# A change to a kernel

A Trainium2 kernel in raw Bass. Each change is traced through the code before it is run; then its result is given, and at the end why.

## The inputs

From the reference program:

~~~python
D_MODEL = 1024
BATCH = 1
SEQ = 512
DEPTH = 1
DEC_BATCH = 8
DEC_SEQ = 4
PAST_LEN = 1024
PAGE_SIZE = 128
NSA_HEADS = 8
NSA_KV = 2
HEAD_DIM = 64
NSA_GROUP = NSA_HEADS // NSA_KV
NSA_W = NSA_HEADS * HEAD_DIM
CMP_STRIDE = 16
CMP_LEN = 2 * CMP_STRIDE
CMP_HID = 128
SEL_BLK = 64
SEL_TOPK = 16
WINDOW = 512
Q_BLOCK = 64
ROPE_THETA = 500000.0
ROPE_DIM = HEAD_DIM // 4
HG_HEADS = 4
HG_DK = 128
HG_DV = 128
HG_W = HG_HEADS * HG_DV
HG_CHUNK = 32
MIX_W = NSA_W + HG_W
MEM_LEN = 256
CA_HEADS = 4
CA_HD = D_MODEL // CA_HEADS
FFN_HID = -(-8 * D_MODEL // (3 * 256)) * 256
IN_SIZES = [NSA_W, 3 * NSA_HEADS] + [NSA_KV * HEAD_DIM] * 6 + [HG_W] * 4
N_IN = sum(IN_SIZES)
EPS = 1e-6
FORCE_SCORE = 1e4
NEG = -1e30
kernel_name = "hymba_nsa_hgrn2_decoder_step"
~~~

The reference program's inputs, by name, type and shape:

~~~text
x_prompt: float32 [1, 512, 1024]
x_sample: float32 [8, 4, 1024]
cache_cmp_k: float32 [1, 80, 128, 2, 64]
cache_cmp_v: float32 [1, 80, 128, 2, 64]
cache_sel_k: float32 [1, 80, 128, 2, 64]
cache_sel_v: float32 [1, 80, 128, 2, 64]
cache_win_k: float32 [1, 8, 512, 2, 64]
cache_win_v: float32 [1, 8, 512, 2, 64]
state_hgrn: float32 [1, 8, 4, 128, 128]
cache_mem_k: float32 [1, 8, 256, 4, 256]
cache_mem_v: float32 [1, 8, 256, 4, 256]
page_table: int32 [8, 8]
mem_prompt: float32 [1, 256, 1024]
norm_mix: float32 [1, 1024]
w_in: float32 [1, 1024, 3352]
cmp_pe_k: float32 [1, 32, 64]
cmp_w1_k: float32 [1, 2048, 128]
cmp_w2_k: float32 [1, 128, 64]
cmp_pe_v: float32 [1, 32, 64]
cmp_w1_v: float32 [1, 2048, 128]
cmp_w2_v: float32 [1, 128, 64]
nsa_out_norm: float32 [1, 512]
hg_lb_logits: float32 [2, 512]
hg_out_norm: float32 [1, 512]
w_out: float32 [1, 1024, 1024]
norm_ca: float32 [1, 1024]
norm_mem: float32 [1, 1024]
ca_wq: float32 [1, 1024, 1024]
ca_wk: float32 [1, 1024, 1024]
ca_wv: float32 [1, 1024, 1024]
ca_wo: float32 [1, 1024, 1024]
norm_ffn: float32 [1, 1024]
ffn_w_gate: float32 [1, 1024, 2816]
ffn_w_up: float32 [1, 1024, 2816]
ffn_w_down: float32 [1, 2816, 1024]
final_norm: float32 [1024]
~~~

## The kernel

This version passes the check below. Parts that the changes do not touch are left out, as marked.

~~~python
from contextlib import ExitStack
import numpy as np
import concourse.bass as bass
from concourse import mybir
F32 = mybir.dt.float32
F32R = mybir.dt.float32r
I32 = mybir.dt.int32
ALU = mybir.AluOpType
ACT = mybir.ActivationFunctionType
AX = mybir.AxisListType.X
P = 128
DM = 1024
KT = DM // P
SEQ = 512
DB, DS = 8, 4
NSMP = DB * DS
TOK = SEQ + NSMP
HALF = TOK // 2
QT = SEQ // P
# ... lines 20 to 22 left out
NH, NG, HD = 8, 2, 64
NR = NH // NG
GW = NG * HD
# ... lines 26 to 28 left out
WIN = 512
CHID = 128
HH, HK = 4, 128
MEM = 256
# ... lines 33 to 37 left out
SCALE = HD ** -0.5
CSCALE = CD ** -0.5
CSEG = PAST // STR
NCB = CSEG - 1
PSEG = SEQ // STR
NPB = PSEG - 1
# ... lines 44 to 51 stand in the diff
    f = np.float32
    rows = np.arange(P)
    parts = {}
    parts["ident"] = np.eye(P)
    parts["causal"] = np.where(rows[None, :] <= rows[:, None], 0.0, NEG)
    t = np.arange(QT)[None, :, None] * P + rows[:, None, None]
# ... lines 58 to 84 left out
    parts["page_row"] = rows[:, None] % PROWS
    parts["bsel"] = (rows[:, None] // DS == np.arange(DB)[None, :])
    at, cols = {}, []
    n = 0
    for k, v in parts.items():
        at[k] = (n, v.shape[1])
# ... lines 91 to 96 stand in the diff
    def item(*n):
        ring.append(n)
    def chunk(*n):
        chunks.append(n)
    def used(*n):
        last[n] = len(ring) - 1
    def half(*n, key=None):
# ... lines 104 to 116 left out
    for c in ("cmp", "sel", "win", "gate", "q0", "q1"):
# ... lines 118 to 123 left out
        else:
            half(c, 0, key=(c, "p"))
        if c == "q0":
            item("gateT")
    for s in range(2):
        item("kT", s)
# ... lines 130 to 152 stand in the diff
            item("PTc", n // 8)
        item("PT", n)
        if n + 2 < len(heads):
            item("S", n + 2)
    for rd in range(2):
        item("sms", rd)
# ... lines 159 to 170 left out
        half(c, 1, key=(c, "s"))
# ... lines 172 to 217 left out
    for n in range(4):
        item("ffd", 2 * n)
        item("ffd", 2 * n + 1)
        for k in range(3):
            chunk("ffd", n, k)
            for m in range(2):
                half("ffd", n, k, m, key=("ffd", 2 * n + m) if k == 2 else None)
# ... lines 225 to 247 stand in the diff
        def sem(name):
            if name not in sems:
                sems[name] = ctx.enter_context(nc.semaphore(name))
            return sems[name]
        base = {}
        def sb(name, cols):
            base[name] = nc.sbuf_base
            return ctx.enter_context(nc.sbuf_tensor(name, [P, cols], F32))
        RS = [ctx.enter_context(nc.psum_tensor(f"ring{k}", [P, 1024], F32)) for k in range(3)]
        HOLD = ctx.enter_context(nc.psum_tensor("hold", [P, 1024], F32))
        psum_full = sem("psum_full")
        psum_free = [sem(f"psum_free{k}") for k in range(3)]
        hold_full, hold_free = sem("hold_full"), sem("hold_free")
        X = sb("x_res", KT * TOK)[:, :].rearrange("p (k t) -> p k t", k=KT)
        H = sb("h_norm", KT * TOK)[:, :].rearrange("p (k t) -> p k t", k=KT)
        MX = sb("mix", KT * TOK)[:, :].rearrange("p (k t) -> p k t", k=KT)
        W = sb("w_ring", WRING * WSLOT)[:, :].rearrange("p (s n) -> p s n", s=WRING)
        CST = sb("cst", sum(n for _, n in cat.values()))
        GV = sb("vectors", ROWV)
# ... lines 267 to 278 left out
        A = sb("arena", ARENA)
        top = {}
        def take(phase, n, first=None):
            at = top.get(phase, 0) if first is None else first
            top[phase] = at + n
            assert top[phase] <= ARENA, (phase, top[phase])
            return A[:, at:at + n]
# ... lines 286 to 290 left out
        qT = take("nsa", NR * TOK).rearrange("p (r t) -> p r t", r=NR)
        qrT = take("nsa", NR * TOK).rearrange("p (r t) -> p r t", r=NR)
        kT = take("nsa", 2 * TOK).rearrange("p (s t) -> p s t", s=2)
        vtok = take("nsa", 5 * 2 * GW).rearrange("p (t s d) -> p t s d", t=5, s=2)
        qbd = take("nsa", 512).rearrange("p (k n) -> p k n", k=2)
        gates = take("nsa", 5 * 24).rearrange("p (t n) -> p t n", t=5)
# ... lines 297 to 307 stand in the diff
        T0 = top["nsa"]
        qtok = take("nsa", 5 * NSAW, T0).rearrange("p (t n) -> p t n", t=5)
# ... lines 310 to 319 stand in the diff
        cS = take("nsa", 64)
        cPn = take("nsa", 64)
        sPT = take("nsa", 1024)
        mPT = take("nsa", 896)
        oacc = take("nsa", 384 + 128 + 64)
# ... lines 325 to 357 left out
        MNH, MNL = [rounded(n, base["arena"] + 4 * at, 2048).rearrange("p (k n) -> p k n", k=KT)
# ... lines 359 to 361 left out
        cb, smx, snm = small[:, 0:2], small[:, 2:6], small[:, 6:10]
# ... lines 363 to 373 left out
        def wsl(name):
            n = chunks[name]
            return W[:, n % WRING, :], wload[n % WRING], 16 * (n // WRING + 1)
        wload = [sem(f"weights_in{k}") for k in range(WRING)]
        rgather = [sem(f"raw_gathered{k}") for k in range(RAWS)]
# ... lines 379 to 384 stand in the diff
            n = raws[name]
            lst = list(raws)
            c = sum(gathered_tile(lst[m]) == gathered_tile(name) for m in range(n % RAWS, n + 1, RAWS))
            return (rgather if gathered_tile(name) else rload)[n % RAWS], 16 * c
        def raw_free(e, n):
            if n < RAWS:
# ... lines 391 to 426 left out
        class SplitsLo:
            def __init__(self, e, ops, first):
                self.e, self.ops, self.x = e, ops, first
            def upto(self, x):
                while self.x <= x:
                    w, kk, cols, _, _ = split_view(list(splits)[self.x])
# ... lines 433 to 438 left out
        def full(e, key):
            e.wait_ge(psum_full, ring[key] + 1)
        def evac(e, key):
            e.wait_ge(psum_free[ring[key] % 3], ring[key] // 3 + 1)
        def slot(key):
            return RS[ring[key] % 3]
        def freed(key):
            return psum_free[ring[key] % 3]
        block = ctx.enter_context(nc.Block())
        @block.tensor
        def _(pe):
            mm, tr = nc.tensor.matmul, nc.tensor.transpose
            def open_item(key):
                i = ring[key]
                if i >= 3:
                    pe.wait_ge(psum_free[i % 3], i // 3)
                return RS[i % 3]
            def open_hold(key):
                if hold[key]:
                    pe.wait_ge(hold_free, hold[key])
                return HOLD
# ... lines 460 to 564 left out
            def cmp_transpose(kv, n):
                s, c = raw_count(("c", kv, n))
                pe.wait_ge(s, c)
                raw = RAW[:, raws[("c", kv, n)] % RAWS, :]
                rows = P if n < 8 else SEQ // 8
                ps = open_item(("xk", kv, n))
                for j in range(8):
                    last = tr(ps[:, j * rows:(j + 1) * rows], raw[0:rows, j * GW:(j + 1) * GW],
                              ident[0:rows, 0:rows])
                    if j < 7:
# ... lines 575 to 601 stand in the diff
                        last = mm(o, w2[:, 0, :], h[:, :, g, :], start=True, stop=True)
                    else:
                        for b in range(cnt):
                            last = mm(ps[0:nb, b * GW + g * HD:b * GW + (g + 1) * HD], h[:, b, g, :], w2[:, 1, :],
                                      start=True, stop=True)
                last.then_inc(psum_full, 1)
            def compressed_scores():
                evac(pe, ("qT", 1, NR - 1))
                evac(pe, ("qT", 1, NR - 2))
                evac(pe, ("qT", 1, NR - 3))
                evac(pe, ("kvc", 0, 2))
                ps = open_item(("pcs",))
                for r in range(NR):
                    for i in range(QT):
                        for g in range(NG):
                            at = g * 512 + (r * QT + i) * NPB
                            last = mm(ps[:, at:at + NPB], qT[g * HD:(g + 1) * HD, r, i * P:(i + 1) * P],
# ... lines 619 to 646 stand in the diff
                    pe.wait_ge(sem("q0_copied"), 1)
                if r == 0 and i == 0:
                    pe.wait_ge(sem("q_padded"), g + 1)
                ps = open_item(("S", n))
                for s in range(2):
                    last = mm(ps[:, s * 512:s * 512 + (i + 1) * P], (qrT if g else qr0)[:, r, i * P:(i + 1) * P],
# ... lines 653 to 663 left out
            def weigh(n):
# ... lines 665 to 673 left out
                   start=True, stop=True)
                for s in range(2):
                    for k in range(i + 1):
                        at = (s * (i + 1) + k) * P
                        last = mm(o[:, 1 + s], PTb[:, n % 2, at:at + P], vtok[:, k, s, g * HD:(g + 1) * HD],
                                  start=(k == 0), stop=(k == i))
# ... lines 680 to 686 stand in the diff
                if n % 8 == 0:
                    ps = open_item(("PTc", i))
                    pe.wait_ge(sem("cmp_probs"), 1)
                    for hh in range(NH):
                        last = tr(ps[0:NPB, hh * P:(hh + 1) * P],
# ... lines 692 to 709 left out
            for rd in range(2):
# ... lines 711 to 720 left out
                mm(ps[:, 0:64], cst("gsum"), cPn, start=True, stop=True).then_inc(psum_full, 1)
                for kind, tiles, hk in (("sk", 8, "Ss"), ("wk", 4, "Sw")):
# ... lines 723 to 733 left out
                    last.then_inc(hold_full, 1)
# ... lines 735 to 750 left out
                for br, kind, tiles in ((1, "sv", 8), (2, "wv", 4)):
                    for b in range(4):
# ... lines 753 to 755 left out
                        rows = slice(32 * b, 32 * b + 32)
# ... lines 757 to 767 left out
                last.then_inc(hold_full, 1)
# ... lines 769 to 951 left out
            for b in range(DB):
# ... lines 953 to 961 left out
                last.then_inc(hold_full if b == DB - 1 else sem("cross_values_used"), 1)
            ps = open_item(("csO",))
            pe.wait_ge(hold_free, hold[("cO",)] + 1)
# ... lines 965 to 992 left out
        class Steps:
            def __init__(self, e, name):
                self.e, self.s, self.n = e, sem(name), 0
            def __call__(self, ins):
                ins.then_inc(self.s, 1)
# ... lines 998 to 1003 left out
        def p4(ps, cols=256):
            return ps[:, 0:4 * cols].rearrange("p (t n) -> p t n", t=4)
        @block.scalar
        def _(act):
            fn = nc.scalar.activation
            step = Steps(act, "act_step")
            COPY, EXP = ACT.Copy, ACT.Exp
            def copy_out(key, out_, in_):
                full(act, key)
                fn(out_, in_, COPY).then_inc(freed(key), 1)
            rms_count = [0]
            def rsqrt(y, m):
# ... lines 1016 to 1018 left out
                fn(y, y, EXP, scale=-0.5).then_inc(sem("rsqrt_guess"), 1)
            split_next = [0]
            def split_to(x):
                while split_next[0] <= x:
# ... lines 1023 to 1026 left out
                    fn(half_of(WH, y, kk, cols), w, COPY).then_inc(sem("weights_hi"), 1)
                    split_next[0] += 1
            def normalized_hi(n):
                for k in range(KT):
                    act.wait_ge(sem("normed_raw"), KT * n + k + 1)
                    fn(OPH[:, k, :], NTS[n][:, k % 2, :], COPY).then_inc(sem("normed_hi"), 1)
# ... lines 1033 to 1041 left out
            for name, dst in (("cmp", None), ("sel", 0), ("win", 1)):
# ... lines 1043 to 1046 left out
                if dst is None:
                    fn(ckcv[:, 0:QT, :], p4(slot(kp)), COPY).then_inc(freed(kp), 1)
                    split_to(x + 3)
                    copy_out(ks_, ckcv[0:NSMP, QT, :], slot(ks_)[0:NSMP, 0:256])
                else:
                    step(fn(ksw[:, 0:QT, dst, :], p4(slot(kp))[:, :, 0:GW], COPY))
                    fn(vtok[:, 0:QT, dst, :], p4(slot(kp))[:, :, GW:256], COPY).then_inc(freed(kp), 1)
# ... lines 1054 to 1056 left out
                    fn(vtok[0:NSMP, QT, dst, :], slot(ks_)[0:NSMP, GW:256], COPY).then_inc(freed(ks_), 1)
            copy_out(("gate", "p"), two(gateT[0:24, :]), halves(slot(("gate", "p")))[0:24])
            split_to(splits[("q0", 1)])
            for n in range(2):
# ... lines 1061 to 1068 left out
                if n == 0:
                    key = ("gateT",)
                    full(act, key)
                    step(fn(gates[:, 0:QT, :], p4(slot(key), 24), EXP, scale=-1.0))
                    fn(gates[0:NSMP, QT, :], slot(key)[0:NSMP, QT * 24:(QT + 1) * 24], EXP,
                       scale=-1.0).then_inc(freed(key), 1)
            for s in range(2):
                copy_out(("kT", s), kT[:, s, :], slot(("kT", s))[:, 0:TOK])
# ... lines 1077 to 1086 stand in the diff
                cnt, nb = (4, NCB) if g4 < 2 else (1, NPB)
                if kv == 0:
                    copy_out(key, kcT[:, 4 * g4:4 * g4 + cnt, 0:nb],
                             slot(key)[:, 0:cnt * nb].rearrange("p (b n) -> p b n", b=cnt))
# ... lines 1091 to 1127 stand in the diff
                act.wait_ge(sem("row_max"), n + 1)
                ps, L = slot(("S", n)), (i + 1) * P
                for s in range(2):
                    at = (g * NR + r) * 3 + 1 + s
                    ins = fn(Pb[:, n % 2, s * 512:s * 512 + L], ps[:, s * 512:s * 512 + L], EXP,
                             bias=snm[:, 2 * (n % 2) + s:2 * (n % 2) + s + 1], scale=SCALE,
                             accum_out=DEN[:, i, at:at + 1])
                    if s:
                        ins.then_inc(freed(("S", n)), 1)
# ... lines 1137 to 1148 left out
            for rd in range(2):
# ... lines 1150 to 1167 left out
                fn(mPT[:, 384:896], slot(key)[:, 384:896], COPY).then_inc(freed(key), 1)
# ... lines 1169 to 1188 left out
            fn(lb, lb, EXP).then_inc(sem("lb_exp"), 1)
# ... lines 1190 to 1192 left out
            for h in range(HH):
                key = ("hf", h)
                full(act, key)
                fn(two(hK[:, h, :]), halves(slot(key)), EXP, scale=-1.0).then_inc(freed(key), 1)
# ... lines 1197 to 1201 left out
            for h in range(HH):
                key = ("hg", h)
                full(act, key)
                fn(two(hG[:, h, :]), halves(slot(key)), EXP, scale=-1.0).then_inc(sem("out_gate_exp"), 1)
                split_to(splits[("hg", 0, 0)] + h + 2)
            def mixed_hi(k):
                fn(OPH[:, k, :], MX[:, k, :], COPY).then_inc(sem("mixed_hi"), 1)
# ... lines 1209 to 1211 left out
            def decays(h):
# ... lines 1213 to 1216 left out
                fn(E0, hB[:, h, :], EXP).then_inc(sem("decay_exp"), 1)
                act.wait_ge(sem("k_decay_in"), h + 1)
                fn(kdec, kdec, EXP).then_inc(sem("k_decay_exp"), 1)
            decays(0)
            for h in range(HH):
# ... lines 1222 to 1224 left out
                fn(kltok[0:NSMP, QT, :], slot(key)[0:NSMP, 512:640], COPY).then_inc(freed(key), 1)
                for L in range(1, len(LEVELS)):
# ... lines 1227 to 1231 left out
                    fn(LE[:, x % 2, 0:w], LD[:, x % 2, 0:w], EXP, scale=-1.0).then_inc(sem("level_exp"), 1)
# ... lines 1233 to 1253 left out
            for k in range(KT):
                act.wait_ge(sem("mem_raw"), k + 1)
                fn(MNH[:, k, :], mnT[:, k, :], COPY).then_inc(sem("mem_hi"), 1)
# ... lines 1257 to 1275 left out
            def cross_exps(i):
                key = ("cS", i)
                act.wait_ge(sem("cross_max"), i + 1)
                for h in range(CH):
                    x = 4 * (i % 2) + h
                    ins = fn(xP[:, i % 2, h * MEM:(h + 1) * MEM], slot(key)[:, h * MEM:(h + 1) * MEM], EXP,
# ... lines 1282 to 1302 left out
            for b2 in range(2):
                ins = fn(yPT[:, :, b2::2, 16 * b2:16 * b2 + 16],
# ... lines 1305 to 1314 left out
            for h in range(CH):
                ins = fn(MX[:, 2 * h:2 * h + 2, SEQ:TOK].rearrange("p k (b t) -> p k b t", b=DB),
# ... lines 1317 to 1320 left out
            ins.then_inc(freed(key), 1)
            evac(act, key)
            act.wait_ge(hold_free, len(hold))
            for i in range(QT):
                evac(act, ("cO", i))
            for k in range(KT):
                fn(OPH[:, k, :], MX[:, k, :], COPY).then_inc(sem("crossed_hi"), 1)
# ... lines 1328 to 1335 left out
            for n in range(FT // 2):
                for m in range(2):
# ... lines 1338 to 1342 left out
                    fn(two(ftmp[:, m, :]), halves(slot(key)), EXP, scale=-1.0).then_inc(sem("gate_exp"), 1)
                    split_to(F0 + 4 * n + m + 2)
                for m in range(2):
# ... lines 1346 to 1348 left out
                    fn(HIDH[:, j, :], htmp, COPY).then_inc(sem("hidden_hi"), 1)
# ... lines 1350 to 1357 left out
        def _(dve):
            v = nc.vector
            tt_, ts, stt, cp = v.tensor_tensor, v.tensor_scalar, v.scalar_tensor_tensor, v.tensor_copy
            step = Steps(dve, "dve_step")
# ... lines 1362 to 1373 left out
            def inverse_rms(key, n, width, scratch):
                full(dve, key)
                if n == TOK:
                    ts(two(MEAN[:, :]), halves(slot(key)), 1.0 / width, EPS, ALU.mult, ALU.add).then_inc(freed(key), 1)
                else:
                    ts(MEAN[:, 0:n], slot(key)[:, 0:n], 1.0 / width, EPS, ALU.mult, ALU.add).then_inc(freed(key), 1)
# ... lines 1380 to 1438 left out
            for rot in range(2):
                for r in range(NR):
                    evac(dve, ("qT", rot, r))
                src = qrT if rot else qT
                for g in range(NG):
                    for r in range(NR):
                        gs = slice(g * HD, (g + 1) * HD)
# ... lines 1446 to 1459 stand in the diff
                dve.wait_ge(sem("gelu_exp"), n + 1)
# ... lines 1461 to 1468 stand in the diff
            c4 = cP.rearrange("p (g r n) -> p g r n", g=NG, r=NR)
            ps4 = slot(key)[:, :].rearrange("p (g n) -> p g n", g=2)[:, :, 0:496].rearrange("p g (r n) -> p g r n", r=NR)
            for g in range(NG):
                ins = tt_(c4[:, g], ps4[:, g], bc(cst("cadd"), 1, NR), ALU.add)
                if g:
                    ins.then_inc(freed(key), 1)
# ... lines 1475 to 1479 left out
            tt_(c3, c3, bc(pmx, 2, NPB), ALU.subtract).then_inc(sem("pcs_in"), 1)
            dve.wait_ge(sem("pcs_exp"), 1)
# ... lines 1482 to 1485 left out
            ts(den, den, 1e-20, None, ALU.max).then_inc(sem("cmp_probs"), 1)
# ... lines 1487 to 1489 left out
            def row_max(n):
# ... lines 1491 to 1500 left out
                ts(snm[:, 2 * (n % 2):2 * (n % 2) + 2], mx, -SCALE, None, ALU.mult).then_inc(sem("row_max"), 1)
            def mix_branches(i, g):
                dve.wait_ge(hold_full, hold[("o", i, g)] + 1)
# ... lines 1504 to 1506 left out
                tt_(osum.rearrange("p (n d) -> p n d", n=12), HOLD[:, 0:768].rearrange("p (n d) -> p n d", n=12),
                    bc(rc12, 2, HD), ALU.mult).then_inc(hold_free, 1)
                dve.wait_ge(hold_free, hold[("o", i, g)] + 1)
# ... lines 1510 to 1519 left out
            for rd in range(2):
# ... lines 1521 to 1527 left out
                tt_(wS[:, 512:544], ps[:, 96:128], cst(f"snew{rd}"), ALU.add).then_inc(freed(key), 1)
                step(v.tensor_reduce(smx1[:, 0:1], cS[:, 0:NCB], AX, ALU.max))
                ts(snm1[:, 0:1], smx1[:, 0:1], -SCALE, None, ALU.mult).then_inc(sem("smp_cmp_in"), 1)
                dve.wait_ge(sem("smp_cmp_exp"), rd + 1)
                step(v.reciprocal(coef[:, 0:1], sden[:, 0:1]))
                ts(cPn, cPn, coef[:, 0:1], None, ALU.mult).then_inc(sem("smp_cmp"), 1)
                key = ("imp", rd)
                full(dve, key)
                v.tensor_reduce(imp, slot(key)[:, 0:64].rearrange("p (j c) -> p j c", c=4), AX,
                                ALU.add).then_inc(freed(key), 1)
# ... lines 1538 to 1542 left out
                dve.wait_ge(hold_full, hold[("Ss", rd)] + 1)
                for q in range(2):
                    ins = tt_(sS[:, q * 512:(q + 1) * 512].rearrange("p (j k e) -> p j k e", j=4, k=16),
                              HOLD[:, q * 512:(q + 1) * 512].rearrange("p (j k e) -> p j k e", j=4, k=16),
                              bc(drop, 2, 8).unsqueeze(1).broadcast_to([P, 4, 16, 8]), ALU.add)
                    if q:
                        ins.then_inc(hold_free, 1)
                        dve.wait_ge(hold_free, hold[("Ss", rd)] + 1)
# ... lines 1551 to 1553 left out
                ts(snm1[:, 1:2], smx1[:, 1:2], -SCALE, None, ALU.mult).then_inc(sem("smp_sel_in"), 1)
                dve.wait_ge(hold_full, hold[("Sw", rd)] + 1)
                cp(wS[:, 0:512], HOLD[:, 0:512]).then_inc(hold_free, 1)
                dve.wait_ge(hold_free, hold[("Sw", rd)] + 1)
# ... lines 1558 to 1560 left out
                ts(snm1[:, 2:3], smx1[:, 2:3], -SCALE, None, ALU.mult).then_inc(sem("smp_win_in"), 1)
# ... lines 1562 to 1567 left out
                dve.wait_ge(hold_full, hold[("PV", rd)] + 1)
                acc = oacc[:, 0:384].rearrange("p (b d) -> p b d", b=3)
                tt_(acc, HOLD[:, 0:384].rearrange("p (b d) -> p b d", b=3), bc(coef[:, 0:3], 2, P),
                    ALU.mult).then_inc(hold_free, 1)
                dve.wait_ge(hold_free, hold[("PV", rd)] + 1)
# ... lines 1573 to 1577 left out
                stt(o3, o2[:, HD:P], cst("isg")[:, 1:2], o2[:, 0:HD], ALU.mult, ALU.add).then_inc(sem("smp_o"), 1)
# ... lines 1579 to 1647 left out
            for h in range(HH):
# ... lines 1649 to 1659 left out
                for c in range(1, QT):
                    ins = stt(Sst[:, c, :], Sst[:, c - 1, :], E0[:, c * P + P - 1:c * P + P],
# ... lines 1662 to 1676 left out
                for L in range(len(LEVELS)):
# ... lines 1678 to 1706 left out
                    tt_(Atmp[:, 0:SEQ // 2].rearrange("p (c n) -> p c n", c=QT),
                        slot(key)[:, 0:SEQ // 2].rearrange("p (c n) -> p c n", c=QT), bc(m, 1, QT),
                        ALU.mult).then_inc(freed(key), 1)
# ... lines 1710 to 1720 left out
                stt(MX[:, 4 + h, :], slot(key)[:, 0:TOK], GV[:, V_HG + h:V_HG + h + 1], RSTD[:, :], ALU.mult,
                    ALU.mult).then_inc(freed(key), 1)
# ... lines 1723 to 1727 left out
            def residual(name, n_norm):
                norm_of[0] = n_norm
                for m in range(KT):
                    key = (name, m)
                    full(dve, key)
                    tt_(two(X[:, m, :]), two(X[:, m, :]), halves(slot(key)), ALU.add).then_inc(freed(key), 1)
# ... lines 1734 to 1747 left out
            for k in range(KT):
                dve.wait_ge(sem("mem_hi"), k + 1)
                ins = tt_(MNL[:, k, :], mnT[:, k, :], MNH[:, k, :].bitcast(F32), ALU.subtract)
            ins.then_inc(sem("mem_normed"), 1)
            normalize_split(1)
            for i in range(QT):
# ... lines 1754 to 1759 left out
                ts(xnm[:, x], xmx[:, x], -CSCALE, None, ALU.mult).then_inc(sem("cross_max"), 1)
# ... lines 1761 to 1773 left out
            dve.wait_ge(hold_full, hold[("cS",)] + 1)
            step(v.tensor_reduce(xmx[:, 0:1], HOLD[:, 0:MEM], AX, ALU.max))
            ts(msc[:, 0:1], xmx[:, 0:1], -CSCALE, None, ALU.mult).then_inc(sem("cross_smp_max"), 1)
            dve.wait_ge(hold_free, hold[("cS",)] + 1)
            step(v.reciprocal(msc[:, 1:2], msc[:, 1:2]))
            ts(yP, yP, msc[:, 1:2], None, ALU.mult).then_inc(sem("cross_smp"), 1)
# ... lines 1780 to 1788 left out
            for n in range(FT // 2):
                for m in range(2):
# ... lines 1791 to 1796 left out
                    tt_(two(t), two(t), halves(slot(key)), ALU.mult).then_inc(freed(key), 1)
                    evac(dve, key)
                for m in range(2):
# ... lines 1800 to 1806 left out
                    dve.sem_inc(freed(key), 1)
# ... lines 1808 to 1812 left out
        def _(pool):
# ... lines 1814 to 1817 left out
            def gather(count):
                for name in gather_list[gathered[0]:gathered[0] + count]:
                    n = raws[name]
                    raw_free(pool, n)
                    if name[0] == "c":
                        src, b = a["cache_cmp_" + "kv"[name[1]]], name[2]
                    else:
                        src, b = a["cache_sel_" + name[0][1]], 4 * name[1] + name[2]
                    g.indirect_dma_start(RAW[:, n % RAWS, :], None, src.rearrange(
                        "l n (r t) g d -> (l n r) (t g d)", r=PROWS), bass.IndirectOffsetOnAxis(
                            PGROW[:, b:b + 1], axis=0)).then_inc(rgather[n % RAWS], 16)
                gathered[0] += count
            pool.wait_ge(psum_full, ring[("xT", KT - 1)] + 1)
            g.memset(qbd.rearrange("p k n -> p (k n)"), 0.0).then_inc(sem("cleared"), 1)
            g.memset(qtok[:, QT, :], 0.0).then_inc(sem("cleared"), 1)
            g.memset(ksw[:, QT, :, :].rearrange("p s d -> p (s d)"), 0.0).then_inc(sem("cleared"), 1)
            pool.wait_ge(sem("pages_in"), 16 * NPAGE)
            pool.wait_ge(sem("cst_in"), 16)
# ... lines 1836 to 1842 stand in the diff
                g.dma_start(flat("p_" + kind).rearrange("(t p) c -> p t c", p=P), src[:, 0:QT]).then_inc(s, 16)
            counts = {"kv_out": 0}
            def kv_store(kind, src):
                store_rows(kind, src, sem("kv_out"))
                counts["kv_out"] += 16
                if kind[:3] != "win":
                    g.dma_start(flat("s_" + kind), src[0:NSMP, QT]).then_inc(sem("kv_out"), 16)
                    counts["kv_out"] += 16
                else:
                    for b in range(DB):
                        at = b * WIN + WIN - DS
                        g.dma_start(flat("s_" + kind)[at:at + DS, :],
                                    src[DS * b:DS * b + DS, QT]).then_inc(sem("kv_out"), 16)
# ... lines 1856 to 1869 left out
                kv_store(name + "_k", ksw[:, :, s, :])
            pool.wait_ge(sem("gates_done"), 1)
            g.dma_start(scr_g, gates[0:NSMP, QT, :]).then_inc(sem("gsmp_out"), 16)
            pool.wait_ge(sem("gsmp_out"), 16)
            for b in range(DB):
# ... lines 1875 to 1886 stand in the diff
            lo = SplitsLo(pool, g, DVE_SPLITS + 1)
            lo.upto(splits[("hi0", 1)])
            gather(12)
            def samples_out(rd):
                pool.wait_ge(sem("smp_o"), rd + 1)
# ... lines 1892 to 1903 left out
            for h in range(HH):
# ... lines 1905 to 1923 left out
                for n in range(2):
                    for b in (2 * h, 2 * h + 1):
                        rows = (WIN - DS) * GW
                        src = a["cache_win_" + "kv"[n]].rearrange("l b t g d -> (l b) (t g d)")[b, DS * GW:WIN * GW]
                        dst = out["s_win_" + "kv"[n]].rearrange("l b t g d -> (l b) (t g d)")[b, 0:rows]
                        g.dma_start(dst.rearrange("(a n) -> a n", a=16),
                                    src.rearrange("(a n) -> a n", a=16)).then_inc(sem("win_out"), 16)
# ... lines 1931 to 1936 left out
            for c, name, src in (("wk", "p_mem_k", mst), ("wv", "p_mem_v", mv)):
# ... lines 1938 to 1940 left out
                g.dma_start(out[name].rearrange("l b (m p) h d -> p (l b m) (h d)", p=P), src).then_inc(sem("mem_out"), 16)
# ... lines 1942 to 1947 left out
        def _(sp):
            def cols(name, at, n):
                return a[name][0, :, at:at + n].rearrange("(k p) n -> p k n", p=P)
            src = {("cmp",): cols("w_in", C_CK, 256), ("sel",): cols("w_in", C_SK, 256),
# ... lines 1952 to 1969 left out
            def weights(name):
                n = chunks[name]
                if n >= WRING:
                    before_ = order[n - WRING]
                    if before_ in chunk_last:
                        sp.wait_ge(psum_full, chunk_last[before_] + 1)
                    else:
                        sp.wait_ge(sem("weights_lo"), max(x for name_, x in splits.items() if name_[:-1] == before_) + 1)
                s = src[name]
                kk, w = s.shape[1], s.shape[2]
                dst, loaded, _ = wsl(name)
                sp.dma_start(dst[:, 0:kk * w].rearrange("p (k n) -> p k n", k=kk), s).then_inc(loaded, 16)
            def raw_tile(name):
                n = raws[name]
                slot_, s = RAW[:, n % RAWS, :], rload[n % RAWS]
                kind = name[0]
                if kind == "c" and name[2] == 8:
                    raw_free(sp, n)
                    sp.wait_ge(sem("cmp_rows_out"), 32)
                    sp.dma_start(slot_[0:SEQ // 8, :], out["p_cmp_" + "kv"[name[1]]].rearrange(
                        "l b (p t) g d -> (l b p) (t g d)", t=8)).then_inc(s, 16)
                elif kind in ("wk", "wv"):
                    raw_free(sp, n)
                    b = 4 * name[1] + name[2]
                    sp.dma_start(slot_[:, 0:512], a["cache_win_" + kind[1]][0, b].rearrange(
                        "(p t) g d -> p (t g d)", t=4)).then_inc(s, 16)
# ... lines 1996 to 1998 left out
            for name, at, rows in (("norm_mix", V_MIX, 8), ("norm_ca", V_CA, 8), ("norm_mem", V_MEM, 8),
                                   ("norm_ffn", V_FFN, 8), ("nsa_out_norm", V_NSA, 4), ("hg_out_norm", V_HG, 4)):
                sp.dma_start(VECS[at:at + rows, :], a[name][0].rearrange("(k p) -> k p", p=P)).then_inc(sem("vec_in"), 16)
# ... lines 2002 to 2009 left out
                weights(c)
            for n in range(NPAGE):
                sp.dma_start(PGID[n * PROWS:(n + 1) * PROWS, :],
                             bc(a["page_table"][:, n], 0, PROWS),
                             allow_slow_non_contiguous=True).then_inc(sem("pages_in"), 16)
# ... lines 2015 to 2022 stand in the diff
                if name[0] != "c":
                    raw_tile(name)
            def state(h):
                if h >= 2:
                    full(sp, ("o", h - 2))
# ... lines 2028 to 2030 left out
            sp.wait_ge(hold_full, hold[("PV", 1)] + 1)
# ... lines 2032 to 2059 left out
            for tt in range(QT + 1):
                evac(sp, ("y", tt))
                if tt < QT:
                    dst, n = out["y_prompt"][0, tt * P:(tt + 1) * P, :], P
                else:
                    dst, n = out["y_sample"].rearrange("b t n -> (b t) n"), NSMP
                sp.dma_start(dst, ymid[0:n, tt % 2, :]).then_inc(sem(f"y_out{tt % 2}"), 16)
# ... lines 2067 to 2089 left out
~~~

## The check

Each version is built for the chip and then run in the instruction-level simulator with its race detector on. The run must end, and the outputs must be finite and agree with the reference within bounds. A version can fail by a data race, a semaphore race, a deadlock, NaN or inf, wrong values, a read of memory that it has not written, or a refusal by the build. The simulator fills memory that was never written with NaN and refuses most reads of bytes that still belong to an earlier tile.

## Change 1, to the kernel above

~~~diff
--- before.py
+++ after.py
@@ -44,8 +44,8 @@
 C_Q, C_G, C_CK, C_SK, C_WK, C_HQ, C_HF, C_HI, C_HG = 0, 512, 536, 792, 1048, 1304, 1816, 2328, 2840
 LEVELS = [0, 1, 2, 4, 8, 16, 32, 64]
 WRING, WSLOT = 2, KT * 256
-ARENA = 27700
-RAWS, XKS = 4, 2
+ARENA = 28100
+RAWS, XKS = 4, 4
 ROWV = 88
 V_MIX, V_CA, V_MEM, V_FFN, V_FIN, V_NSA, V_HG, V_LB, V_PEK, V_PEV = 0, 8, 16, 24, 32, 40, 44, 48, 56, 72
 def constants():
@@ -91,6 +91,9 @@
         n += v.shape[1]
         cols.append(v.astype(f))
     return at, np.ascontiguousarray(np.concatenate(cols, 1), dtype=f)
+CGROUPS = [(0, 2), (0, 0), (0, 1), (1, 2), (1, 0), (1, 1)]
+def group_tiles(kv, g4):
+    return [8] if g4 == 2 else [4 * g4 + j for j in range(4)]
 def plan():
     ring, last, chunks = [], {}, []
     splits, free, signalled = [], [], [0]
@@ -130,23 +133,27 @@
     for rot in range(2):
         for r in range(NR):
             item("qT", rot, r)
-    seqs = [(g, j) for g in range(2) for j in range(4)] + [(2, 0)]
     for kv in range(2):
         chunk("w1", kv)
-        item("pe", kv)
-        for n in range(len(seqs)):
-            item("xk", kv, n)
-            if kv and n == 1:
-                item("kvc", 0, 2)
-            if kv and n == 3:
-                item("pcs")
-            if n == 7:
-                item("kvc", kv, 0)
-        item("kvc", kv, 1)
-        used("w1", kv)
+    def tiles(x):
+        for n in group_tiles(*CGROUPS[x]):
+            item("xk", CGROUPS[x][0], n)
+    for x in range(3):
+        tiles(x)
+    item("kvc", 0, 2)
+    tiles(3)
+    tiles(4)
+    item("kvc", 0, 0)
+    used("w1", 0)
+    item("pcs")
+    item("kvc", 0, 1)
+    tiles(5)
+    item("kvc", 1, 2)
+    item("kvc", 1, 0)
+    used("w1", 1)
     heads = [(i, g, r) for i in range(QT) for g in range(NG) for r in range(NR)]
     item("S", 0)
-    item("kvc", 1, 2)
+    item("kvc", 1, 1)
     item("S", 1)
     for n in range(len(heads)):
         if n % 8 == 0:
@@ -225,23 +232,23 @@
     item("sum", 3)
     for tt in range(QT + 1):
         item("y", tt)
-    hold = [("h", kv, g) for kv in range(2) for g in range(3)] + [("o", i, g) for i in range(QT) for g in range(NG)]
+    hold = [("h",) + x for x in CGROUPS] + [("o", i, g) for i in range(QT) for g in range(NG)]
     for rd in range(2):
         hold += [("Ss", rd), ("Sw", rd), ("PV", rd)]
     hold += [("cS",), ("cO",)]
-    raws = [("c", kv, n) for kv in range(2) for n in range(len(seqs))]
+    raws = [("c", kv, n) for kv, g4 in CGROUPS for n in group_tiles(kv, g4)]
     for rd in range(2):
         raws += [(k, rd, b) for k in ("sk", "wk", "sv", "wv") for b in range(4)]
     return ({n: i for i, n in enumerate(ring)}, {n: i for i, n in enumerate(hold)}, last,
             {n: i for i, n in enumerate(chunks)}, {n: i for i, n in enumerate(splits)}, free,
-            {n: i for i, n in enumerate(raws)}, seqs, heads)
+            {n: i for i, n in enumerate(raws)}, heads)
 def bc(ap, axis, n):
     ap = ap.unsqueeze(axis)
     shape = list(ap.shape)
     shape[axis] = n
     return ap.broadcast_to(shape)
 def build(nc, a, out, cat):
-    ring, hold, chunk_last, chunks, splits, split_free, raws, seqs, heads = plan()
+    ring, hold, chunk_last, chunks, splits, split_free, raws, heads = plan()
     ctx = ExitStack()
     with ctx:
         sems = {}
@@ -297,11 +304,12 @@
         gsmp = take("nsa", 6).rearrange("p (r n) -> p r n", r=2)
         DEN = take("nsa", 4 * 24).rearrange("p (i n) -> p i n", i=4)
         RAW = take("nsa", RAWS * 1024).rearrange("p (s n) -> p s n", s=RAWS)
-        XK = take("nsa", XKS * 1024).rearrange("p (s n) -> p s n", s=XKS)
+        XKA = take("nsa", XKS * 1024)
+        XK = XKA.rearrange("p (s n) -> p s n", s=XKS)
         HX = take("nsa", 2 * 504).rearrange("p (s n) -> p s n", s=2)
         HT = take("nsa", 504)
-        qr0 = XK.rearrange("p s n -> p (s n)").rearrange("p (r t) -> p r t", r=NR)
-        gateT = XK[:, 0, 0:TOK]
+        qr0 = XKA[:, 0:NR * SEQ].rearrange("p (r t) -> p r t", r=NR)
+        gateT = XKA[:, 0:TOK]
         kcT = take("nsa", 9 * NCB).rearrange("p (b n) -> p b n", b=9)
         vc = take("nsa", 9 * GW).rearrange("p (b n) -> p b n", b=9)
         w2 = take("nsa", 2 * HD).rearrange("p (k n) -> p k n", k=2)
@@ -310,10 +318,12 @@
         ckcv = take("nsa", 5 * 256).rearrange("p (t n) -> p t n", t=5)
         ksw = take("nsa", 5 * 256).rearrange("p (t s d) -> p t s d", t=5, s=2)
         rtmp = [take("nsa", 320) for _ in range(4)]
+        XKB = take("nsa", 4 * 1024, T0)
+        XKP = take("nsa", 4 * 3 * 64, T0 + 5120)
         Pb = take("nsa", 2 * 1024, T0).rearrange("p (s n) -> p s n", s=2)
         PTb = take("nsa", 2 * 1024).rearrange("p (s n) -> p s n", s=2)
         cP = take("nsa", 992)
-        PTc = take("nsa", 2 * 1024).rearrange("p (s n) -> p s n", s=2)
+        PTc = qT.rearrange("p r t -> p (r t)")[:, 0:2 * 1024].rearrange("p (s n) -> p s n", s=2)
         osum = take("nsa", 768)
         sS = take("nsa", 1056, T0)
         wS = take("nsa", 544)
@@ -379,6 +389,10 @@
         rload = [sem(f"raw_in{k}") for k in range(RAWS)]
         cload = [sem(f"cross_in{k}") for k in range(3)]
         sload = [sem(f"state_in{k}") for k in range(2)]
+        def block_rows(x):
+            return XKP if CGROUPS[x][1] == 2 else (XKA, XKB)[CGROUPS[x][1]]
+        def group_bank(x):
+            return HOLD[:, x % 2 * 512:x % 2 * 512 + 512]
         def gathered_tile(name):
             return (name[0] == "c" and name[2] < 8) or name[0] in ("sk", "sv")
         def raw_count(name):
@@ -575,27 +589,38 @@
                         yield
                 last.then_inc(psum_full, 1)
                 yield
-            def cmp_hidden(kv, n, between=()):
+            def cmp_hidden(x, between=(), each=0):
                 between = iter(between)
-                g4, j = seqs[n]
-                rows, nb = (P, NCB) if n < 8 else (SEQ // 8, NPB)
-                w = wsl(("w1", kv))[0].rearrange("p (k n) -> p k n", k=16)
-                evac(pe, ("xk", kv, n))
-                x = XK[:, n % XKS, 0:8 * rows].rearrange("p (m g s e) -> p m g e s", m=4, g=NG, e=2)
-                if j == 0:
-                    open_hold(("h", kv, g4))
-                o = HOLD[:, j * 2 * NCB:j * 2 * NCB + 2 * nb].rearrange("p (g s) -> p g s", g=NG)
+                kv, g4 = CGROUPS[x]
+                w, s, c = wsl(("w1", kv))
+                w = w.rearrange("p (k n) -> p k n", k=16)
+                if g4 == 2:
+                    pe.wait_ge(s, c)
+                    pe.wait_ge(sem("pe_column"), kv + 1)
+                for n in group_tiles(kv, g4):
+                    evac(pe, ("xk", kv, n))
+                if x >= 2:
+                    pe.wait_ge(hold_free, x - 1)
+                ng, nb = (3, NPB) if g4 == 2 else (8, NCB)
+                v = block_rows(x).rearrange("p (m a s e) -> p m a e s", m=4, a=ng, e=2)
+                o = group_bank(x)[:, 0:ng * nb].rearrange("p (a s) -> p a s", a=ng)
                 for k in range(16):
                     half, e, m = k // 8, k // 4 % 2, k % 4
-                    last = mm(o, w[:, k, :], x[:, m, :, e, half:half + nb], start=(k == 0), stop=(k == 15))
-                    if k == 15 and (j == 3 or n == 8):
+                    last = mm(o, w[:, k, :], v[:, m, :, e, half:half + nb], start=(k == 0), stop=(k == 15))
+                    if k == 15:
                         last.then_inc(hold_full, 1)
-                    next(between, None)
+                    for _ in range(each):
+                        next(between, None)
+            def cmp_tiles(*groups):
+                for x in groups:
+                    for n in group_tiles(*CGROUPS[x]):
+                        yield from cmp_transpose(CGROUPS[x][0], n)
             def cmp_out(kv, g4):
                 ps = open_item(("kvc", kv, g4))
-                pe.wait_ge(sem("cmp_hid"), kv * 3 + g4 + 1)
+                x = CGROUPS.index((kv, g4))
+                pe.wait_ge(sem("cmp_hid"), x + 1)
                 cnt, nb = (4, NCB) if g4 < 2 else (1, NPB)
-                h = HX[:, g4 % 2, 0:cnt * 2 * nb].rearrange("p (b g n) -> p b g n", b=cnt, g=NG)
+                h = HX[:, x % 2, 0:cnt * 2 * nb].rearrange("p (b g n) -> p b g n", b=cnt, g=NG)
                 for g in range(NG):
                     if kv == 0:
                         o = ps[g * HD:(g + 1) * HD, 0:cnt * nb].rearrange("p (b n) -> p b n", b=cnt)
@@ -619,28 +644,20 @@
                                       kcT[g * HD:(g + 1) * HD, 8, 0:NPB], start=True, stop=True)
                 last.then_inc(psum_full, 1)
             pe.wait_ge(sem("w2_in"), 32)
-            for kv in range(2):
-                w, s, c = wsl(("w1", kv))
-                w = w.rearrange("p (k n) -> p k n", k=16)
-                pe.wait_ge(s, c)
-                ps = open_item(("pe", kv))
-                evac(pe, ("vec",))
-                for k in range(16):
-                    last = mm(ps[:, 0:1], w[:, k, :], GV[:, V_PEK + 16 * kv + k:V_PEK + 16 * kv + k + 1],
-                              start=(k == 0), stop=(k == 15))
-                last.then_inc(psum_full, 1)
-                for _ in cmp_transpose(kv, 0):
-                    pass
-                for n in range(1, len(seqs)):
-                    cmp_hidden(kv, n - 1, cmp_transpose(kv, n))
-                    if kv and n == 1:
-                        cmp_out(0, 2)
-                    if kv and n == 3:
-                        compressed_scores()
-                    if n == 7:
-                        cmp_out(kv, 0)
-                cmp_hidden(kv, 8)
-                cmp_out(kv, 1)
+            for _ in cmp_tiles(0):
+                pass
+            cmp_hidden(0, cmp_tiles(1), 2)
+            cmp_hidden(1, cmp_tiles(2), 2)
+            cmp_out(0, 2)
+            cmp_hidden(2, cmp_tiles(3, 4), 3)
+            cmp_out(0, 0)
+            cmp_hidden(3)
+            compressed_scores()
+            cmp_out(0, 1)
+            cmp_hidden(4, cmp_tiles(5), 2)
+            cmp_out(1, 2)
+            cmp_hidden(5)
+            cmp_out(1, 0)
             def score(n):
                 i, g, r = heads[n]
                 if n == 0:
@@ -680,7 +697,7 @@
                 if r == NR - 1:
                     last.then_inc(hold_full, 1)
             score(0)
-            cmp_out(1, 2)
+            cmp_out(1, 1)
             score(1)
             for n in range(len(heads)):
                 i = heads[n][0]
@@ -1077,10 +1094,9 @@
             for rot in range(2):
                 for r in range(NR):
                     copy_out(("qT", rot, r), (qrT if rot else qT)[:, r, :], slot(("qT", rot, r))[:, 0:TOK])
-            def gelu_exp(n):
-                act.wait_ge(sem("gelu_in"), n + 1)
-                g4 = n % 3
-                w = 504 if g4 < 2 else 2 * NPB
+            def gelu_exp(x):
+                act.wait_ge(sem("gelu_in"), x + 1)
+                w = 504 if CGROUPS[x][1] < 2 else 2 * NPB
                 fn(HT[:, 0:w], HT[:, 0:w], EXP, scale=-2 * 0.7978845608028654).then_inc(sem("gelu_exp"), 1)
             def cmp_result(kv, g4):
                 key = ("kvc", kv, g4)
@@ -1091,37 +1107,53 @@
                 else:
                     copy_out(key, vc[0:nb, 4 * g4:4 * g4 + cnt, :],
                              slot(key)[0:nb, 0:cnt * GW].rearrange("p (b n) -> p b n", b=cnt))
-            for kv in range(2):
-                copy_out(("pe", kv), cb[:, kv:kv + 1], slot(("pe", kv))[:, 0:1])
-                for n in range(9):
-                    rows = P if n < 8 else SEQ // 8
-                    key = ("xk", kv, n)
-                    full(act, key)
-                    dst = XK[:, n % XKS, 0:8 * rows].rearrange("p (m g s) -> p m g s", m=4, g=NG)
-                    from_ = slot(key)[:, 0:8 * rows].rearrange("p (m a s) -> p m a s", m=4, a=2)
-                    for g in range(NG):
-                        for e in range(2):
-                            ins = fn(dst[e * HD:(e + 1) * HD, :, g, :], from_[g * HD:(g + 1) * HD, :, e, :], COPY)
-                            if g and e:
-                                ins.then_inc(freed(key), 1)
-                            else:
-                                step(ins)
-                    if kv and n == 1:
-                        cmp_result(0, 2)
-                    if kv and n == 4:
-                        act.wait_ge(sem("pcs_in"), 1)
-                        fn(cP, cP, EXP, scale=SCALE).then_inc(sem("pcs_exp"), 1)
-                    if n == 6:
-                        gelu_exp(3 * kv)
-                    if n == 7:
-                        cmp_result(kv, 0)
-                gelu_exp(3 * kv + 1)
-                cmp_result(kv, 1)
-                if kv:
-                    act.wait_ge(hold_full, hold[("h", 1, 2)] + 1)
-                    fn(qr0[0:HD], qrT[0:HD, :, 0:SEQ], COPY).then_inc(sem("q0_copied"), 1)
-                gelu_exp(3 * kv + 2)
+            def cmp_rows(x, j):
+                kv, g4 = CGROUPS[x]
+                rows = P if g4 < 2 else SEQ // 8
+                key = ("xk", kv, group_tiles(kv, g4)[j])
+                full(act, key)
+                if g4 < 2:
+                    dst = block_rows(x).rearrange("p (m b g s) -> p m b g s", m=4, b=4, g=NG)[:, :, j]
+                else:
+                    dst = block_rows(x).rearrange("p (m g s) -> p m g s", m=4, g=3)
+                from_ = slot(key)[:, 0:8 * rows].rearrange("p (m a s) -> p m a s", m=4, a=2)
+                for g in range(NG):
+                    for e in range(2):
+                        ins = fn(dst[e * HD:(e + 1) * HD, :, g, :], from_[g * HD:(g + 1) * HD, :, e, :], COPY)
+                        if g and e:
+                            ins.then_inc(freed(key), 1)
+                        else:
+                            step(ins)
+            cmp_rows(0, 0)
+            for j in range(4):
+                cmp_rows(1, j)
+            act.wait_ge(sem("t_stored"), 1)
+            for j in range(4):
+                cmp_rows(2, j)
+                if j == 0:
+                    gelu_exp(0)
+            cmp_result(0, 2)
+            cmp_rows(3, 0)
+            for j in range(4):
+                if j == 1:
+                    gelu_exp(1)
+                cmp_rows(4, j)
+            cmp_result(0, 0)
+            gelu_exp(2)
+            act.wait_ge(sem("pcs_in"), 1)
+            fn(cP, cP, EXP, scale=SCALE).then_inc(sem("pcs_exp"), 1)
+            cmp_result(0, 1)
+            for j in range(4):
+                cmp_rows(5, j)
+                if j == 0:
+                    gelu_exp(3)
             cmp_result(1, 2)
+            gelu_exp(4)
+            cmp_result(1, 0)
+            act.wait_ge(hold_full, hold[("h", 1, 0)] + 1)
+            fn(qr0[0:HD], qrT[0:HD, :, 0:SEQ], COPY).then_inc(sem("q0_copied"), 1)
+            gelu_exp(5)
+            cmp_result(1, 1)
             split_to(splits[("hi0", 1)])
             def exps(n):
                 i, g, r = heads[n]
@@ -1446,14 +1478,30 @@
                         o = qbd[gs, rot, :].rearrange("p (b g r t) -> p b g r t", b=DB, g=NG, r=NR)[:, :, g, r, :]
                         step(cp(o, src[gs, r, SEQ:TOK].rearrange("p (b t) -> p b t", b=DB)))
                 dve.sem_inc(sem("q_diag"), 1)
+            def pe_column(kv):
+                evac(dve, ("vec",))
+                if kv == 0:
+                    step(v.memset(XKP.rearrange("p (m a n) -> p m a n", m=4, a=3)[:, :, 2], 0.0))
+                else:
+                    dve.wait_ge(hold_full, hold[("h", 0, 2)] + 1)
+                src = GV[:, V_PEK + 16 * kv:V_PEK + 16 * kv + 16].rearrange("p (h e m) -> p h e m", h=2, e=2)
+                dst = XKP.rearrange("p (m a s e) -> p a s e m", m=4, a=3, e=2)[:, 2, 0:2]
+                for half in range(2):
+                    ins = cp(dst[:, half], src[:, half])
+                    if half:
+                        ins.then_inc(sem("pe_column"), 1)
+                    else:
+                        step(ins)
+            pe_column(0)
             def gelu(n):
-                g4 = n % 3
+                kv, g4 = CGROUPS[n]
                 w = 504 if g4 < 2 else 2 * NPB
-                x, t = HX[:, g4 % 2, 0:w], HT[:, 0:w]
-                dve.wait_ge(hold_full, hold[("h", n // 3, g4)] + 1)
-                evac(dve, ("pe", n // 3))
-                ts(x, HOLD[:, 0:w], cb[:, n // 3:n // 3 + 1], None, ALU.add).then_inc(hold_free, 1)
-                dve.wait_ge(hold_free, hold[("h", n // 3, g4)] + 1)
+                x, t, ps = HX[:, n % 2, 0:w], HT[:, 0:w], group_bank(n)
+                dve.wait_ge(hold_full, hold[("h", kv, g4)] + 1)
+                if g4 == 2:
+                    step(cp(cb[:, kv:kv + 1], ps[:, w:w + 1]))
+                ts(x, ps[:, 0:w], cb[:, kv:kv + 1], None, ALU.add).then_inc(hold_free, 1)
+                dve.wait_ge(hold_free, hold[("h", kv, g4)] + 1)
                 step(tt_(t, x, x, ALU.mult))
                 step(ts(t, t, 0.044715, 1.0, ALU.mult, ALU.add))
                 tt_(t, t, x, ALU.mult).then_inc(sem("gelu_in"), 1)
@@ -1461,8 +1509,10 @@
                 step(ts(t, t, 1.0, None, ALU.add))
                 step(v.reciprocal(t, t))
                 tt_(x, x, t, ALU.mult).then_inc(sem("cmp_hid"), 1)
-            for n in range(3):
-                gelu(n)
+            gelu(0)
+            pe_column(1)
+            gelu(1)
+            gelu(2)
             key = ("pcs",)
             dve.wait_ge(sem("t_stored"), 1)
             full(dve, key)
@@ -1836,7 +1886,7 @@
             g.tensor_scalar(PGROW[:, :], PGID[:, :], float(PROWS), cst("page_row"), ALU.mult,
                             ALU.add).then_inc(sem("page_rows"), 1)
             pool.wait_ge(sem("page_rows"), 1)
-            gather(RAWS)
+            gather(RAWS - 1)
             def flat(name):
                 return out[name].rearrange("l b t g d -> (l b t) (g d)")
             def store_rows(kind, src, s):
@@ -1875,12 +1925,11 @@
                 rd, q = b // 4, 32 * (b % 4)
                 g.dma_start(gsmp[q:q + 32, rd, :],
                             scr_g[DS * b:DS * b + DS, :].rearrange("t (h n) -> h t n", h=NH)).then_inc(sem("gsmp_in"), 16)
-            gather(8 - RAWS)
             pool.wait_ge(sem("kv_out"), counts["kv_out"])
             pool.wait_ge(sem("cmp_rows_out"), 32)
             pool.sem_inc(sem("t_stored"), 1)
-            gather(8)
-            pool.wait_ge(hold_full, hold[("h", 1, 2)] + 1)
+            gather(16 - (RAWS - 1))
+            pool.wait_ge(hold_full, hold[("h", 1, 0)] + 1)
             g.memset(qr0[HD:P], 0.0).then_inc(sem("q_padded"), 1)
             pool.wait_ge(sem("q0_copied"), 1)
             g.memset(qrT[0:HD, :, 0:SEQ], 0.0).then_inc(sem("q_padded"), 1)
@@ -2015,8 +2064,8 @@
             for c in order[2:8]:
                 weights(c)
             raw_tile(("c", 0, 8))
+            raw_tile(("c", 1, 8))
             weights(("hi0",))
-            raw_tile(("c", 1, 8))
             weights(("hi1",))
             weights(("hf", 0))
             for name in raws:
~~~

### Trace

1. Hunks in order.
- Constants: `ARENA` 27700→28100, `XKS` 2→4. `RAWS` stays 4.
- `CGROUPS`, `group_tiles` are new: six groups (0,2),(0,0),(0,1),(1,2),(1,0),(1,1).
- `plan`: ring order of `xk`, `kvc`, `pcs`. `pe` items are gone, and `used("w1",·)` moves. `hold` and `raws` follow `CGROUPS`, and `seqs` is gone.
- Arena: `XKA` of 4096 columns; `XKB` at T0; `XKP` at T0+5120; `PTc` over `qT`.
- `block_rows`, `group_bank`: HOLD split into two banks.
- PE: `cmp_hidden` per group, `cmp_tiles`, `cmp_out` with `x%2`, new sequence.
- ACT: `cmp_rows`, new order, new wait on `t_stored`.
- DVE: `pe_column`, `gelu` by group.
- Pool: gathers 3+13, waits on ("h",1,0). SP: raw tile ("c",1,8) before weights hi0.

2. Space. T0 grows by 2048. The longest printed tail was Pb+PTb+cP+PTc+osum = 2048+2048+992+2048+768 = 7904. Without PTc that tail is 5856, and the rtmp tail is 2560+1280+1280+1280 = 6400. The printed peak grows 2048+6400−7904 = 544 columns against 400 more in `ARENA`. Do the printed takes fit? Printed nsa takes to T0: 4352+1088+1280+512+120+6+96+4096+4096+1008+504+567+1152+128 = 19005, and +6400 = 25405, below 28100. Lines 286-290 and the SBUF total are left out, so the last 2695 columns cannot be accounted for.

3. Overlays. qtok is T0..+2560, ckcv ..3840, ksw ..5120, rtmp ..6400. XKB ..4096 covers qtok, ckcv and 256 columns of ksw. XKP 5120..5888 covers rtmp only. cP is 4096..5088, touching neither XKB nor XKP. osum 5088..5856 overlaps XKP, but `mix_branches` comes after all groups.

4. Can ACT write XKB while its old bytes are being stored? `act.wait_ge(sem("t_stored"), 1)` precedes `cmp_rows(2, j)`. Pool raises it after `kv_out` and `cmp_rows_out` reach full counts. The qtok transposes ended before ACT's own `copy_out(("qT",...))`. XKB is ordered. XKP over rtmp: DVE passed `evac(dve, ("qT", rot, r))`, and ACT evacuated those slots itself.

5. Shapes. Large group: 4·4·2·128 = 4096 columns, viewed a=8, s=64, e=2. `half:half+63` reaches 64. Output is 8·63 = 504, inside a 512-word bank. Order b,g,n equals `cmp_out`'s view. Small group: 4·3·64 = 768, s=32, output 3·31 = 93. TensorE into one 2 KiB bank is legal.

6. Positional column. `dst` puts k = (half,e,m) at a=2, s=half. Output a=2, s=0 reads s=half for each k, so column 62 sums w[k]·GV[k], which is the removed `pe` matmul. `w` is 62 in `ps[:, w:w+1]`. The `v.memset` fills the remaining a=2 bytes before first read; ACT fills a=0,1 for all 64 rows. No NaN enters. `evac(dve, ("vec",))` replaces PE's wait on GV. cb is read after `step`, so the stale-scalar hazard stated in the Trainium skill's page "VectorE: DVE Perf Modes" is covered. cb[:,0] serves groups 0-2, cb[:,1] groups 3-5, each written at its g4==2 group first.

7. XKP reuse. `cmp_rows(3,0)` follows `gelu_exp(0)`, whose `gelu_in` ≥1 follows hold_full ≥1, hence group 0's matmuls. `pe_column(1)` waits hold_full ≥1. PE group 3 waits `pe_column` ≥2 and evac of ("xk",1,8).

8. XKA reuse. `cmp_rows(4,0)` is issued before `gelu_exp(1)`. Is anything holding it behind group 1's reads? ACT first runs `cmp_result(0, 2)`, and PE issues `cmp_out(0, 2)` after `cmp_hidden(1,...)`. The Trainium skill's page "TensorE: Matmul & The Clock Gate" has matmuls start and complete in program order, so that full count covers group 1. XKB for group 5: `cmp_result(0, 0)` follows `cmp_hidden(2)` likewise. gateT and XKA: ACT already awaited ("gateT",). qr0 waits hold_full ≥5, which is group 4, the last XKA reader; group 5 uses XKB.

9. HOLD banks. x≥2 waits hold_free ≥x−1: x=2 needs 1, x=3 needs 2, x=5 needs 4. Each means group x−2 was read. DVE reads bank x%2 while PE fills the other, so the collision rule is respected. ("o",0,0) is index 6 and needs hold_free 6, as produced.

10. HX. gelu(2) writes slot 0, last read by `cmp_out(0,2)`; its hold_full ≥3 comes after that on PE. gelu(3): `cmp_out(0,0)` precedes `cmp_hidden(3)`. gelu(4): `cmp_out(0,1)` precedes hidden 4. gelu(5): `cmp_out(1,2)` precedes hidden 5.

11. Interleaving. `cmp_transpose` yields 7+1 times per tile. hidden(0): 16·2 = 32 nexts for 4·8 = 32 yields, so the last `then_inc` is issued before the 32nd yield. hidden(2): 48 nexts for 40. hidden(4): 32 for 32. PE's ring order is xk(0,8), xk(0,0..7), kvc(0,2), xk(1,8), xk(1,0..3), kvc(0,0), pcs, kvc(0,1), xk(1,4..7), kvc(1,2), kvc(1,0), S0, kvc(1,1), S1, equal to `plan`. ACT's evacuation order agrees up to kvc(1,0).

12. Raw tiles. n=0 is (0,8) by SP, 1..8 gathered, 9 is (1,8) by SP, 10..17 gathered. `gather(3)` fills 1,2,3 with no wait. n=4 comes after `t_stored`, which needs stores of earlier phases only. 3+13 = 16, the same total as 4+4+8. SP's n=9 takes slot 1 behind n=5. The body of `raw_free` is left out.

13. Weights. hi0 replaces w1,0 after kvc(0,0), issued after hidden(2), the last kv=0 group. hi1 replaces w1,1 after kvc(1,0), after hidden(5). Both w1 chunks stay in order.

14. Deadlock? ACT `gelu_exp(1)` needs gelu(1), hold_full 2: already issued. PE hidden(3) needs `pe_column` 2, after gelu(0). ACT's `pcs_in` wait needs `compressed_scores`, issued before `cmp_out(0,1)`; DVE reaches it after gelu(2), whose exp ACT has issued. `gelu_exp(3)` needs hold_full 4, already issued; DVE's call for n=3..5 is left out. `gelu_exp(4)` needs group 4; `gelu_exp(5)` needs group 5. score(0) needs q0_copied, issued after `cmp_result(1, 0)`, and pool's memset after hold_full 5. No cycle appears.

15. PTc over qT: writes follow PTc transposes, which wait `cmp_probs`, hence `compressed_scores` finished. The qbd copies on DVE precede that on its own chain. Whether a later phase reuses qT's bytes early is in left-out lines.

16. Forecast: no printed line gives a fault. The riskiest new access is `cmp_rows(4, 0)` into XKA ahead of `gelu_exp(1)`, closed by `cmp_result(0, 2)`. The residue is unseen: arena sum, total SBUF and other overlays of qT. The version should pass.

Verdict before the run: it passes the check (chance of passing: 77 in 100).

### Result

The version passed the check. It also gave the right result on a Trainium2 chip.

## Why change 1 passed

A near version failed with a data race:

~~~text
RaceCondition: Single-core race (core 0)
WRITE(arena) without proper synchronization with prior op WRITE(arena) which is Activation instruction #58, but this WRITE is only synchronized with Activation instructions through #57.
Prior Instruction I-9175 : ACT Activation wait:S[psum_full]>=33 out=[dt.float32@arena_set+26685:[[28100, 64], [192, 4], [1, 64]]] in=[dt.float32@ring2_set:[[1024, 64], [128, 4], [1, 64]], 0, 1, 0] func=ActivationFunctionType.Copy  update:S[act_step]++1
Current Instruction I-10715 : DVE Memset wait:S[psum_free0]>=1 out=[dt.float32@arena_set+26685:[[28100, 128], [1, 768]]] mode=Const constant=0  update:S[dve_step]++1
~~~

From that version to this one:

~~~diff
--- before.py
+++ after.py
@@ -1482,5 +1482,5 @@
                 evac(dve, ("vec",))
                 if kv == 0:
-                    step(v.memset(XKP, 0.0))
+                    step(v.memset(XKP.rearrange("p (m a n) -> p m a n", m=4, a=3)[:, :, 2], 0.0))
                 else:
                     dve.wait_ge(hold_full, hold[("h", 0, 2)] + 1)
~~~

The easiest place to break is `XKP`, which two engines fill with no wait between them. ACT's `cmp_rows(0, 0)` copies block rows into a=0 and a=1 of `"p (m g s) -> p m g s", m=4, g=3`. DVE's `pe_column(0)` clears and fills a=2. DVE's only wait there is `evac(dve, ("vec",))`, which says nothing of ACT's later copies. The line that keeps this right is `v.memset(XKP.rearrange("p (m a n) -> p m a n", m=4, a=3)[:, :, 2], 0.0)`: the clear touches columns 128 to 191 of each 192, and ACT touches 0 to 127, so no order is needed.

The near version wrote `v.memset(XKP, 0.0)`. Its message shows the Memset I-10715 on `[1, 768]` at offset 26685, ordered only through Activation #57, against the copy I-9175 (#58) with `[192, 4], [1, 64]` at the same offset. That copy is g=0, e=0, on 64 partitions. A late memset would erase copied rows; that loss on a chip is likely, but not run. The rule comes from the message and the code: overlapping writes by two engines need a wait.

Reuse is closed separately. `pe_column(1)` waits for `hold_full`, and PE waits for `pe_column` and the evacuated tile before it reads.

The trace in hindsight. The forecast was right. Step 6 decided the tightest point: it gave a=2 to the memset and a=0,1 to ACT. It used that split against NaN and never said that the two writes are unordered, so the real risk closed only by implication. Step 16 ranked `cmp_rows(4, 0)` first instead; its closure in step 8 holds.

Steps 2, 12, 14 and 15 left doubts on unprinted lines. The message settles the arena: `XKP` at 26685 puts T0 at 21565, so 2560 columns lie beyond the 19005 printed, and the `rtmp` tail ends at 27965, under 28100. The pass settles, for this run, total SBUF space, `raw_free`, the later DVE `gelu` calls and other overlays of `qT`.

To carry over. When one tile is filled by two engines after a change, compare the exact partitions and columns of every write, initial clears included, and ask for a wait wherever two writes overlap in both.
